# A change to a kernel

A Trainium2 kernel in raw Bass. Each change is traced through the code before it is run; then its result is given, and at the end why.

## The inputs

From the reference program:

~~~python
D_MODEL = 2048
BATCH = 1
SEQ = 256
DEPTH = 1
RET_HEADS = 4
RET_HEAD_DIM = 256
RET_WIDTH = RET_HEADS * RET_HEAD_DIM
RET_CHUNK = 128
RET_ROPE_THETA = 10000.0
MOBA_HEADS = 8
MOBA_HEAD_DIM = 128
MOBA_WIDTH = MOBA_HEADS * MOBA_HEAD_DIM
MOBA_BLOCK = 256
MOBA_TOPK = 3
MOBA_Q_CHUNK = 64
ROPE_THETA = 500000.0
ROT_DIM = MOBA_HEAD_DIM // 4
D_FF = 5632
CONV_WIDTH = 3
EPS = 1e-6
IN_SIZES = (RET_WIDTH, RET_WIDTH, RET_WIDTH, RET_WIDTH,
            MOBA_WIDTH, MOBA_WIDTH, MOBA_WIDTH,
            D_MODEL, D_MODEL)
IN_TOTAL = sum(IN_SIZES)
BRANCH_WIDTH = 1024
N_BRANCH = 3
A_HEADS = 8
A_KV_HEADS = 2
A_HEAD_DIM = 128
A_WIDTH = A_HEADS * A_HEAD_DIM
IDX_HEADS = 16
IDX_DIM = 64
TOPK_MAX = 256
IDX_SCALE = (IDX_DIM ** -0.5) * (IDX_HEADS ** -0.5)
A_SCALE = A_HEAD_DIM ** -0.5
B_HEADS = 8
B_Q_RANK = 512
B_KV_RANK = 256
B_NOPE = 128
B_ROPE = 64
B_QK_DIM = B_NOPE + B_ROPE
B_V = 128
B_WIDTH = B_HEADS * B_V
B_SCALE = B_QK_DIM ** -0.5
ROPE_THETA_2 = 10000.0
def setup_inputs(seed=0):
    out = dict(first_inputs(seed))
    for name, value in second_inputs(seed + 1).items():
        if name != "x":
            out[name + "_2"] = value
    return out
def setup_inputs(seed=0):
    import zlib
    import numpy as np
    out = dict(_drawn_inputs(seed))
    spreads = {}
    factors = {'ret_norm_w': 3.061,
     'conv_b': 6.304,
     'norm_g_2': 5.932,
     'mem_norm_g_2': 8.0,
     'a_q_norm_g_2': 8.0,
     'a_k_norm_g_2': 8.0,
     'b_q_lat_norm_g_2': 8.0,
     'b_kv_lat_norm_g_2': 8.0,
     'b_q_norm_g_2': 8.0,
     'b_k_norm_g_2': 8.0,
     'c_q_norm_g_2': 8.0,
     'c_k_norm_g_2': 8.0}
    for name, (base, spread) in spreads.items():
        noise = np.random.default_rng([zlib.crc32(name.encode()), seed]).standard_normal(out[name].shape)
        drawn = base * np.exp(spread * noise) if base else spread * noise
        out[name] = __import__('jax').numpy.asarray(drawn.astype(out[name].dtype))
    for name, factor in factors.items():
        out[name] = (out[name] * factor).astype(out[name].dtype)
    return out
~~~

## The kernel

This version passes the check below. Parts that the changes do not touch are left out, as marked.

~~~python
from contextlib import ExitStack
import concourse.bass as bass
import numpy as np
from concourse import mybir
F32 = mybir.dt.float32
F32R = mybir.dt.float32r
I32 = mybir.dt.int32
ALU = mybir.AluOpType
ACT = mybir.ActivationFunctionType
AX_X = mybir.AxisListType.X
ds = bass.ds
P = 128
D = 2048
S = 256
T = S // P
FF = 5632
CH = 512
GK = 2
KT = D // P
# ... lines 20 to 25 left out
NCH = D // CH
GD = KT // GK
# ... lines 28 to 36 left out
PHASES = [
    ("moba_proj", 6 * GD, 6), ("ret_proj", 8 * GD, 8), ("merge_moba", NCH * (GD + GW), 2 * NCH),
    ("gates_ret", NCH * GD, NCH), ("up_ret", NCH * GW, NCH), ("out1", NCH * GD, NCH), ("mem0", GD, 1),
# ... lines 40 to 50 left out
PAR = {}
# ... lines 52 to 57 left out
NPAR = _columns(PAR, ("attn", KT), ("ffn", KT), ("norm2", KT), ("mem", KT), ("ret", 8), ("aq", 1), ("ak", 1),
                ("lat", 6), ("cq", 2), ("ck", 2), ("bqn", 1), ("bkn", 1), ("brope", 128), ("conv", 4 * NFT), ("rel", 32))
# ... lines 60 to 114 left out
        self.wait, self.sem, self.total, self.k, self.i, self.per = wait, sem, 0, 0, 0, 0
# ... lines 116 to 119 left out
    def enter(self, i, per):
        self.total, self.k, self.i, self.per = self.total + self.k, 0, i, per
    def leave(self, n):
        assert self.k == self.per, (self.k, self.per)
        self.total, self.k, self.i, self.per = self.total + n * self.per, 0, 0, 0
def build(nc, x_in, mem_in, w_stream, params, final_w, pos_pack, constants, out):
    with ExitStack() as ctx:
        def sem(name):
            return ctx.enter_context(nc.semaphore(name))
        START = DMA_SCRATCH + P
        cursor = [START]
        def take(nbytes):
            at = cursor[0]
            cursor[0] += nbytes
            return at
        def sb(name, shape, dt, at):
            return nc.alloc_sbuf_tensor_at(name, shape, dt, offset=at)
        KB = 1024
        at_x, at_ht, at_pa, at_pb, at_u2 = take(16 * KB), take(32 * KB), take(36 * KB), take(16 * KB), take(16 * KB)
        at_u0, at_u1 = take(16 * KB), take(16 * KB)
        X = sb("X", [P, T, D], F32, at_x)
        HT = sb("HT", [P, KT, 2, S], F32R, at_ht)
        PA = sb("PA", [P, T, 4096], F32, at_pa)
        PAC = sb("PAC", [P, 8, T, CH], F32, at_pa)
        PB = sb("PB", [P, T, D], F32, at_pb)
# ... lines 145 to 150 stand in the diff
        SGX = sb("SGX", [P, NCH * T * CH], F32, at_sgx)
        QB = sb("QB", [P, T, 1536], F32, at_pa)
        KVB = sb("KVB", [P, T, 2048], F32, at_u0)
        U = [sb("U0", [P, 8, 2, S], F32R, at_u0), sb("U1", [P, 8, 2, S], F32R, at_u1),
             sb("U2", [P, 8, 2, S], F32R, at_u2)]
        ACTT = sb("ACTT", [P, FT, 2, S], F32R, at_u0)
        FINALW = sb("FINALW", [P, D], F32, at_u0 + 8 * KB)
        FU = sb("FU", [P, FT, S + 2], F32, at_u1)
        FC = sb("FC", [P, FT, S], F32, at_u1 + 4160)
        FY = sb("FY", [P, 2, S], F32, at_u1 + 4160 + 4 * KB)
        FA = sb("FA", [P, FT, S], F32, at_pa + 16 * KB)
        FP = sb("FP", [P, FT, S], F32, at_pa + 20 * KB)
        DECAY = sb("DECAY", [P, 4, CAUS], F32, at_u2 + 8 * KB)
        CKV = sb("CKV", [P, T, 2 * W], F32, at_sgx)
        JUNK = sb("JUNK", [P, T, D], F32, at_u1)
        BIAS = sb("BIAS", [P, REL_HEADS, CAUS], F32, at_u2)
        BIASL = sb("BIASL", [P, REL_HEADS, CAUS], F32, at_u1)
        LATT = sb("LATT", [P, 6, 2, S], F32R, at_sgx + 4 * KB)
        SG = {"merge_moba": sb("SG_MOBA", [P, T, CH], F32, at_u2), "merge_c": sb("SG_C", [P, T, CH], F32, at_u2 + 12 * KB),
              "merge_a": sb("SG_A", [P, T, CH], F32, at_pa + 12 * KB)}
        TMP = sb("TMP", [P, T, CH], F32, at_pa + 16 * KB)
        SQQ = sb("SQQ", [P, T, 1536], F32, at_x)
        SQK = sb("SQK", [P, T, 8, P], F32, at_pa + 12 * KB)
        QK = sb("QK", [P, 2, T, 256], F32, at_x)
        QKT = sb("QKT", [P, 2, 2, S], F32, at_x + 4 * KB)
# ... lines 176 to 180 left out
        ANG = sb("ANG", [P, 2, T, 32], F32, at_u1)
        ANGI = sb("ANGI", [P, T * 32], I32, at_u1 + KB)
# ... lines 183 to 204 left out
        MSC = sb("MSC", [P, T, NCH], F32, take(32))
        MST = sb("MST", [P, 2, T, 8], F32, take(128))
# ... lines 207 to 216 left out
            o, n = CON[name]
            return CONST[0:rows, o:o + n]
        def par(name, k=0, n=1):
            o = k + PAR[name][0]
            return PARAM[:, ds(o, n)]
        def gate_chunk(col):
            return SGX[:, ds(col * T, T * CH)].rearrange("p (t n) -> p t n", t=T)
        ident = con("ident")
        IK, IW, KV_LAT, KPE = slice(0, 64), 64, slice(80, 336), slice(336, 400)
        PB_KV, PB_Z, PB_KPE = slice(512, 768), 768, slice(768 + W, 768 + W + 64)
        def rows(dram):
            return dram.rearrange("(t p) d -> p t d", p=P)
        raw_landed = [sem(f"raw_landed{s}") for s in range(RING)]
        hi_split = sem("hi_split")
        lo_split = sem("lo_split")
        group_used = sem("group_used")
        prod_free = sem("prod_free")
        ffn_free = sem("ffn_free")
        ffn_copied = sem("ffn_copied")
        ffn_sum = sem("ffn_sum")
        ffn_conv = sem("ffn_conv")
        ffn_silu = sem("ffn_silu")
        ffn_prod = sem("ffn_prod")
        ffn_hi = sem("ffn_hi")
# ... lines 241 to 246 stand in the diff
        warm_ready = sem("warm_ready")
        attn_loaded = sem("attn_loaded")
        par_loaded = sem("par_loaded")
        pos_loaded = sem("pos_loaded")
        norm_ms = sem("norm_ms")
        norm_rstd = sem("norm_rstd")
        norm_rows = sem("norm_rows")
        x_sq = sem("x_sq")
        tr_done = sem("tr_done")
        tr_hi = sem("tr_hi")
        tr_lo = sem("tr_lo")
        qk_raw = sem("qk_raw")
        qk_ms = sem("qk_ms")
        qk_fixed = sem("qk_fixed")
        qk_tr = sem("qk_tr")
        qkt_ready = sem("qkt_ready")
        scores = sem("scores")
        maxima = sem("maxima")
        probs = sem("probs")
        pt_done = sem("pt_done")
        pt_ready = sem("pt_ready")
        pv_done = sem("pv_done")
        o_ms = sem("o_ms")
        o_rstd = sem("o_rstd")
# ... lines 271 to 291 left out
        x_back = sem("x_back")
        idx_fixed = sem("idx_fixed")
        idx_tr = sem("idx_tr")
        idx_ready = sem("idx_ready")
        idx_dots = sem("idx_dots")
        idx_relu = sem("idx_relu")
        idx_sum = sem("idx_sum")
        sel_ready = sem("sel_ready")
        a_ms = sem("a_ms")
        bq_sq = sem("bq_sq")
        bk_sq = sem("bk_sq")
        bq_ms = sem("bq_ms")
        bk_ms = sem("bk_ms")
        lat_ms = sem("lat_ms")
        lat_rstd = sem("lat_rstd")
        lat_rows = sem("lat_rows")
        half_done = sem("half_done")
        out_ready = sem("out_ready")
        out_stored = sem("out_stored")
        dve_chain = sem("dve_chain")
        pool_chain = sem("pool_chain")
        act_chain = sem("act_chain")
        pool_held = sem("pool_held")
        block = ctx.enter_context(nc.Block())
        MOBA = dict(d=[128], causal=True, dv=128, scale=128 ** -0.5, u=1)
# ... lines 317 to 323 stand in the diff
            return [k for k in range(2 * q + 2 if q else 0, 2 * q + 4) if k < KT]
        PAIRS = 8
        TOPK_AT = 2 * PAIRS + 2
        def h3_tiles(p):
            return range(3 * p - 26 if p > 9 else 0, min(3 * p - 23, KT)) if p >= 9 else ()
        def merged_tiles(p):
            c, r = p // GW - 1, p % GW
            return [4 * c + 2 * (r - 1), 4 * c + 2 * (r - 1) + 1] if r in (1, 2) and c >= 0 else []
        @block.sync
        def _(sp):
            stream = w_stream.rearrange("g p (k n) -> g p k n", k=GK)
            def load(g, g_index, slot):
                sp.dma_start(RAW[:, slot], stream[g_index].rearrange("g p k n -> (g p) k n")).then_inc(raw_landed[slot], 16)
            for g in range(RING):
                cols = slice(g * CH, (g + 1) * CH)
                sp.dma_start(X[:, :, cols], rows(x_in)[:, :, cols]).then_inc(x_first[g], 16)
                load(g, ds(g, 1), g)
            with sp.Fori(1, GROUPS // RING) as r:
                for s in range(RING):
                    sp.wait_ge(lo_split, r * RING + (s + 1 - RING))
                    load(None, ds(r * RING + s, 1), s)
            for g in range(GROUPS // RING * RING, GROUPS):
                sp.wait_ge(lo_split, g + 1 - RING)
                load(g, ds(g, 1), g % RING)
        @block.gpsimd
        def _(pool):
# ... lines 350 to 362 left out
            def rotate(x1, x2, cos, sin, t1, t2, last_sem):
# ... lines 364 to 367 left out
                link(pool.tensor_tensor(x1, x1, t1, ALU.subtract))
# ... lines 369 to 387 left out
            with pool.Fori(0, 4) as h:
# ... lines 389 to 391 left out
                for a in range(2):
# ... lines 393 to 397 left out
                    link(pool.tensor_tensor(y1, y1, tmp, ALU.subtract))
# ... lines 399 to 411 left out
            with pool.Fori(0, NCH) as i:
                for seg in range(3):
# ... lines 414 to 416 left out
                    pool.tensor_tensor(DI[:], q, k, ALU.subtract).then_inc(dist_ready, 1)
# ... lines 418 to 436 left out
            with pool.Fori(0, 2) as i:
                for p in range(4):
                    hold(idx_tr, At(1 + p, i, 4).count())
                    src = PAC[:, ds(i + 5, 1), :, p * P:(p + 1) * P].rearrange("p a t d -> p (a t) d")
                    pool.tensor_copy(QK[:, 0, :, 0:P], src).then_inc(idx_fixed, 1)
# ... lines 442 to 467 left out
            with pool.Fori(0, 4) as i:
# ... lines 469 to 481 left out
                gains = par("brope", 0, 128).rearrange("p (a d) -> p a d", a=2).unsqueeze(2).broadcast_to([P, 2, T * 2, 64])
# ... lines 483 to 489 left out
        def _(pe):
# ... lines 491 to 506 left out
            def product(g, n, j, nq, left, steps=None, before=None, cols=CH):
                pe.wait_ge(prod_free, n.count(1))
                for q in range(nq):
                    if before:
                        before(j + q)
                    rows_product(g, n.base, j + q, q, nq, left, cols)
                    if steps:
                        steps(j + q)
            def products(name, parts, i, steps=None, before=None):
                per = sum(nq for nq, _ in parts)
                j = 0
                for m, (nq, left) in enumerate(parts):
                    g, n = At(GROUP0[name], i, per), At(PROD0[name] + m, i, len(parts))
                    product(g, n, j, nq, left, (lambda p: steps(i, p)) if steps else None, before)
                    j += nq
            def product_loop(name, iters, parts, steps=None, first=0):
                with pe.Fori(first, iters) as i:
                    products(name, parts, i, steps)
            def straight(name, count, nq, left, steps=None, before=None):
                for m in range(count):
                    product(At(GROUP0[name]), At(PROD0[name] + m), m * nq, nq, left, steps, before)
            def transposes(name, src, ks):
                for k in ks:
                    at = TR[name] + k
                    if at >= 4:
                        pe.wait_ge(tr_lo, at - 3)
                    for t in range(T):
                        ins = pe.transpose(PS[:, 4 + at % 4, t * P:(t + 1) * P], src[:, t, k * P:(k + 1) * P], ident)
                    ins.then_inc(tr_done, 1)
            def as_it_arrives(name, src):
                def before(q):
# ... lines 538 to 540 left out
                    transposes(name, src, pairs_ahead(q))
                    pe.wait_ge(tr_lo, TR[name] + 2 * q + 2)
                return before
# ... lines 544 to 600 left out
            def first_group():
                pe.wait_ge(x_first[0], 16)
                transposes("h1", X, pairs_ahead(0))
# ... lines 604 to 610 left out
                pe.wait_ge(tr_lo, GK)
# ... lines 612 to 621 left out
            arriving = as_it_arrives("h1", X)
# ... lines 623 to 647 left out
                                    OH[:, k.base % 2, 4 * b:4 * b + 4, :].rearrange("p q s -> p (q s)"), start=True, stop=True)
                ins.then_inc(bias_done, 1)
            pe.wait_ge(rel_lo, 1)
            product_loop("gates_ret", 2, [(GD, HT)] * 2, bias_step)
            pe.wait_ge(head_out, RET0 + 4 + 1)
            def up_steps(name, chunks_before):
                def steps(p):
                    if merged_tiles(p):
                        if name == "merged1":
                            pe.wait_ge(bias_copied, NBIAS + 1)
                        pe.wait_ge(merged_ready, chunks_before + p // GW)
                        transposes(name, MERGED[name], merged_tiles(p))
                return steps
            def out_steps(name, chunks_before):
                def steps(p):
                    if p in (1, 2):
                        pe.wait_ge(merged_ready, chunks_before + NCH)
                        transposes(name, MERGED[name], merged_tiles(NCH * GW + p))
                def before(p):
                    if p in (0, 6):
                        pe.wait_ge(tr_lo, TR[name] + (12 if p == 0 else KT))
                return steps, before
            straight("up_ret", NCH, GW, U[0], up_steps("merged1", 0))
            steps, before = out_steps("merged1", 0)
            def mem0_steps(p):
# ... lines 673 to 685 stand in the diff
                pe.wait_ge(ffn_free, u.count(1))
                for q in range(GD):
                    if before:
                        before(q)
                    def body(slot):
                        late = q == 0 and products_before is not None
                        for fs in ((2, 3), (0, 1)) if late else (range(FT),):
                            if late and 0 in fs:
                                pe.wait_ge(prod_free, 2 + products_before)
                            for kk in range(GK):
                                k = q * GK + kk
                                for f in fs:
                                    pe.matmul(PS[:, half + f, :], WH[:, slot, kk, f * P:(f + 1) * P], HT[:, k, :, :],
                                              start=k == 0, stop=False, skip_group_check=True)
                                for f in fs:
                                    ins = pe.matmul(PS[:, half + f, 0:S], WL[:, slot, kk, f * P:(f + 1) * P], HT[:, k, 0, :],
                                                    start=False, stop=k == KT - 1, skip_group_check=True)
                        return ins
                    group(g, j + q, body)
            def ffn_down(g, u, j, blk, products_before=None):
                for c in range(NCH):
                    v = At(u.base + c // 2, u.i, u.per)
                    if c % 2 == 0:
                        pe.wait_ge(ffn_free, v.count(1))
                    if c == 0:
# ... lines 711 to 726 left out
            def h2_rest(q):
                if q < 4:
                    pe.wait_ge(norm_rows, 3)
                    transposes("h2", ROWS, [8 + 2 * q, 9 + 2 * q])
                pe.wait_ge(tr_lo, TR["h2"] + 2 * q + 2)
# ... lines 732 to 739 left out
            straight("mem1", 1, GD, MEMT)
            ffn_down(At(GROUP0["ffn_down"]), At(4 * FB - 2), 0, At(FB - 1), PROD0["mem2"])
            pe.wait_ge(ffn_free, 2 + 4 * FB - 1)
            def h3_steps(p):
                if p == 9:
                    pe.wait_ge(norm_rows, 5)
                transposes("h3", ROWS, h3_tiles(p))
            straight("mem2", 2, GD, MEMT, h3_steps)
            pe.wait_ge(tr_lo, TR["h3"] + KT)
# ... lines 749 to 776 left out
            def latent_tiles(_, p):
                if 3 <= p < 6:
                    pe.wait_ge(lat_rows, 1)
                    transposes("lat", PB, [2 * p - 6, 2 * p - 5])
# ... lines 781 to 787 left out
            pe.wait_ge(tr_lo, TR["lat"] + 6)
# ... lines 789 to 856 left out
            straight("up_b", NCH, GW, U[2], up_steps("merged2", NCH))
            steps, before = out_steps("merged2", NCH)
            straight("out2", NCH - 1, GD, HT, steps, before)
# ... lines 860 to 877 left out
        def _(act):
            ch = Chain(act.wait_ge, act_chain)
            link = ch.link
            def split(g, j):
# ... lines 882 to 884 left out
                act.activation(WH[:, g.slot(j)], RAW[:, g.slot(j)], ACT.Copy).then_inc(hi_split, 1)
            def evacuate(n, end, dst):
                act.wait_ge(group_used, end)
                pair = 2 * (n.base % 2)
                act.activation(dst, PS[:, pair:pair + 2, :], ACT.Copy).then_inc(prod_free, 1)
            def evacuations(name, g, i, p, per_iter, dst, func=ACT.Copy, x_scale=False):
                if p % GD == GD - 1:
# ... lines 892 to 895 left out
                    o = dst(i * (per_iter * CH) + c * CH if n.per else c * CH)
# ... lines 897 to 900 left out
            def scaled_by_x(o, pair, func):
                for t in range(T):
                    ins = act.activation(o[:, t], PS[:, pair + t, :], func, scale=XR[:, t:t + 1])
                return ins
            def project(name, iters, dst, steps=None, links=0, first=0, func=ACT.Copy):
                with act.Fori(first, iters) as i:
                    ch.enter(i, links)
                    g = At(GROUP0[name], i, 2 * GD)
                    for p in range(2 * GD):
                        split(g, p + RING)
                        evacuations(name, g, i, p, 2, dst, func, name in ("moba_proj", "ret_proj", "gates_ret"))
                        if steps:
                            steps(i, p)
                ch.leave(iters - first)
            def mean_squares(pairs, scale, done, junk=None):
                for n, (src, acc) in enumerate(pairs):
                    o = junk if junk is not None else PS[:, 4:8, :].rearrange("p b n -> p (b n)")
                    ins = act.activation(o, src, ACT.Square, scale=scale, accum_out=acc)
# ... lines 919 to 921 left out
            def transposed(name, dst, ks, gain):
                for k in ks:
                    at = TR[name] + k
                    act.wait_ge(tr_done, at + 1)
                    act.activation(dst[:, k, 0, :], PS[:, 4 + at % 4, 0:S], ACT.Copy,
                                   scale=par(gain, k) if gain else 1.0).then_inc(tr_hi, 1)
            def head_transpose(br, H, gains, parts=2):
                act.wait_ge(qk_tr, H.count(2))
                for a in range(parts):
                    whole = len(set(br["d"])) == 1 and not gains
                    for c, n in enumerate([P] if whole else br["d"]):
                        w = S * len(br["d"]) if whole else S
                        dst = QKT[:, a].rearrange("p c s -> p (c s)")[0:n, c * S:c * S + w]
                        ins = act.activation(dst, PS[0:n, 4 + a, c * S:c * S + w], ACT.Copy,
                                             scale=par(gains[a], c) if gains and c < PAR[gains[a]][1] else 1.0)
# ... lines 937 to 943 left out
            def head_probs(br, H):
                act.wait_ge(pt_done, H.count(1))
                n = CAUS if br["causal"] else 512
                act.activation(PT[:, 0:n], PS[:, 7, 0:n], ACT.Copy).then_inc(pt_ready, 1)
            def head_output(br, H, h):
                act.wait_ge(ot_done, H.count(1))
                nd = br["dv"] // P
                for c in range(nd):
                    dst = U[br["u"]][:, ds(h * nd + c, 1), 0, :]
                    ins = act.activation(dst, PS[:, 5:6, c * S:(c + 1) * S], ACT.Copy,
                                         scale=par("ret", h * nd + c) if br is RET else 1.0)
# ... lines 955 to 963 left out
            act.dma_start(PARAM[:, 0:KT], params[:, 0:KT]).then_inc(attn_loaded, 16)
# ... lines 965 to 967 left out
            act.activation(JK[:, 0:2], JK[:, 0:2], ACT.Copy)
# ... lines 969 to 972 left out
            transposed("h1", HT, pairs_ahead(0)[0:2], "attn")
            split(At(0), 0)
            transposed("h1", HT, pairs_ahead(0)[2:], "attn")
            split(At(0), 1)
            for q in range(1, GD):
                for j in range(SPLIT_FIRST[q - 1] + 1, SPLIT_FIRST[q] + 1):
                    split(At(0), j)
                transposed("h1", HT, pairs_ahead(q), "attn")
            g = At(GROUP0["moba_proj"])
            for p in range(GD - 1, 2 * GD):
                if p >= GD:
                    split(g, p + RING)
                if p == GD - 1:
                    act.dma_start(CONST[:, NFIRST:NCON], constants[:, NFIRST:NCON]).then_inc(tables_loaded, 16)
                    act.dma_start(PARAM[:, KT:], params[:, KT:]).then_inc(par_loaded, 16)
                    act.dma_start(POSI[:], pos_pack[:, POSN:POSN + 2]).then_inc(pos_loaded, 16)
                    act.dma_start(DECAY[:].rearrange("p h n -> p (h n)"), constants[:, NCON:]).then_inc(decay_loaded, 16)
                if p in (GD, GD + 1):
# ... lines 991 to 993 left out
                    ins = act.activation(JUNK[:, t, :], X[:, t, :], ACT.Square, scale=D ** -0.5, accum_out=XR[:, t:t + 1])
                    if t:
                        ins.then_inc(norm_ms, 1)
                if p in (GD + 3, 2 * GD - 1):
# ... lines 998 to 1000 left out
                    scaled_by_x(MQKV[:, :, c * CH:(c + 1) * CH], 2 * c, ACT.Copy).then_inc(prod_free, 1)
            act.wait_ge(par_loaded, 16)
            act.activation(REL[:, 0, :], par("rel", 0, 32), ACT.Copy).then_inc(rel_hi, 1)
            act.wait_ge(ang_ready, 1)
            act.wait_ge(tables_loaded, 16)
            for a in range(2):
                act.activation(ROPE[:, 1, a], ANG[:, 0], ACT.Sin)
                ins = act.activation(ROPE[:, 0, a], ANG[:, 1], ACT.Sin, scale=-1.0, bias=con("hpi"))
# ... lines 1009 to 1018 left out
            def merge(name, iters, chunks, links=0, steps=None):
                per = chunks * (GD + GW)
                with act.Fori(0, iters) as i:
                    ch.enter(i, links)
                    g = At(GROUP0[name], i, per)
                    for p in range(per):
                        split(g, p + RING)
                        if steps:
                            steps(i, p)
# ... lines 1028 to 1050 left out
            def bias_step(i, p):
# ... lines 1052 to 1057 left out
                act.activation(BE[:].rearrange("p (b q) s -> p b (q s)", b=2), PS[0:64, 4:6, :], ACT.Copy).then_inc(bias_copied, 1)
# ... lines 1059 to 1061 left out
            act.dma_start(MEMR[:], rows(mem_in)).then_inc(mem_loaded, 16)
            project("gates_ret", 2, gate_chunk, bias_step, func=ACT.Sigmoid)
            for p in range(NCH * GW):
                split(At(GROUP0["up_ret"]), p + RING)
                if p == 1:
                    act.wait_ge(bias_stored, 16 * (NBIAS + 1))
                if p % GW == 1:
                    cols = slice(p // GW * CH, (p // GW + 1) * CH)
                    act.dma_start(X[:, :, cols], rows(x_in)[:, :, cols]).then_inc(x_loaded, 16)
                transposed("merged1", HT, merged_tiles(p), None)
                if p == 3:
                    act.wait_ge(mem_loaded, 16)
                    for t in range(T):
                        ins = act.activation(JUNK[:, t, :], MEMR[:, t, :], ACT.Square, scale=D ** -0.5, accum_out=MS[:, t:t + 1])
                    ins.then_inc(norm_ms, 1)
            def chunk_squares(c):
                act.wait_ge(prod_free, 2 + PROD0["out1"] + c + 1)
                if c == 0:
                    act.wait_ge(norm_ms, 2)
                for t in range(T):
                    ins = act.activation(JUNK[:, t, c * CH:(c + 1) * CH], X[:, t, c * CH:(c + 1) * CH], ACT.Square,
                                         scale=D ** -0.5, accum_out=MSC[:, t, c:c + 1])
                return ins
            for p in range(NCH * GD):
                split(At(GROUP0["out1"]), p + RING)
                if p in (1, 2):
# ... lines 1088 to 1095 stand in the diff
                g = At(GROUP0["mem0"])
                evacuations("mem0", g, 0, p, 1, lambda c: CKV[:, :, c:c + CH])
                split(g, p + RING)
                if p == 0:
                    chunk_squares(NCH - 1).then_inc(x_sq, 1)
                if p >= 4:
                    transposed("h2", HT, [2 * p - 8, 2 * p - 7], "ffn")
            def up_copy(u, end, f, tile):
                act.wait_ge(group_used, end)
                if tile.per or tile.base >= FT:
                    act.wait_ge(ffn_sum, tile.count(1 - FT))
                act.activation(FC[:, f, :], PS[:, 4 * (u.base % 2) + f, 0:S], ACT.Copy).then_inc(ffn_copied, 1)
            def silu(tile, f, blk):
                act.wait_ge(ffn_conv, tile.count(1))
                act.activation(FA[:, f, :], FY[:, f % 2, :], ACT.Silu).then_inc(ffn_silu, 1)
            def block_hi(blk, end):
                act.wait_ge(ffn_prod, blk.count(1))
                if end is not None:
                    act.wait_ge(group_used, end)
                act.activation(ACTT[:, :, 0, :], FP[:], ACT.Copy).then_inc(ffn_hi, 1)
            g0 = GROUP0["ffn"]
            for p in range(2 * GD):
                if p < 4:
                    transposed("h2", HT, [8 + 2 * p, 9 + 2 * p], "ffn")
                split(At(g0), p + RING)
# ... lines 1121 to 1146 left out
            for p in range(2 * GD):
# ... lines 1148 to 1152 left out
                if p in (4, 5):
                    act.wait_ge(x_done, p - 2)
                    ins = act.activation(PS[:, 4:8, :].rearrange("p b n -> p (b n)"), X[:, p - 4, :], ACT.Square,
                                         scale=D ** -0.5, accum_out=MST[:, 0, 0, p - 4:p - 3])
# ... lines 1157 to 1163 left out
                transposed("h3", HT, h3_tiles(p), "norm2")
# ... lines 1165 to 1183 left out
            with act.Fori(0, 4) as i:
                ch.enter(i, 3)
                g = At(GROUP0["a_proj"], i, 2 * GD)
                for p in range(2 * GD):
                    split(g, p + RING)
                    if p % GD == GD - 1:
                        c = p // GD
                        dst = PAC[:, ds(i * 2 + c, 1)].rearrange("p a t n -> p (a t) n")
                        evacuate(At(PROD0["a_proj"] + c, i, 2), g.count(p + 1), dst)
# ... lines 1193 to 1197 left out
            def index_step(p):
                if p % 2 and p // 2 < PAIRS:
                    act.wait_ge(idx_tr, p // 2 + 2)
                    if p == 1:
                        act.activation(QKT[:, 1, 0, :], PS[:, 5, 0:S], ACT.Copy)
                    act.activation(QKT[:, 0, 0, :], PS[:, 4, 0:S], ACT.Copy).then_inc(idx_ready, 1)
# ... lines 1204 to 1211 left out
                elif p > TOPK_AT:
                    for src, acc in squares[4 * (p - TOPK_AT - 1):4 * (p - TOPK_AT)]:
                        link(act.activation(JK[:, 0:P], src, ACT.Square, scale=P ** -0.5, accum_out=acc))
            def latent_squares(t):
                act.activation(JUNK[:, t, 0:512], PB[:, t, 0:512], ACT.Square, scale=512 ** -0.5, accum_out=MS[:, t:t + 1])
                act.activation(JUNK[:, t, 512:768], PAC[:, 7, t, KV_LAT], ACT.Square, scale=1 / 16.0, accum_out=MS[:, 2 + t:3 + t])
                return act.activation(JUNK[:, t, 768:832], PAC[:, 7, t, KPE], ACT.Square, scale=192 ** -0.5,
# ... lines 1219 to 1231 left out
            def gates_b(name, chunk, count, steps=None):
                for p in range(count * GD):
                    split(At(GROUP0[name]), p + RING)
                    evacuations(name, At(GROUP0[name]), 0, p, count, lambda c: gate_chunk(chunk * CH + c), ACT.Sigmoid)
                    if steps:
                        steps(p)
            def latent_steps(p):
                if p == 2:
                    act.activation(PB[:, :, PB_Z:PB_Z + W], PB[:, :, PB_Z:PB_Z + W], ACT.Silu).then_inc(gate_ready, 1)
                elif 3 <= p < 6:
                    transposed("lat", LATT, [2 * p - 6, 2 * p - 5], "lat")
# ... lines 1243 to 1250 left out
            scale = 192 ** -0.5
            def square_q(c):
                act.wait_ge(prod_free, 2 + n0 + c + 1)
                cols = slice(c * CH, (c + 1) * CH)
                return act.activation(SQQ[:, :, cols], QB[:, :, cols], ACT.Square, scale=scale)
            def square_k(c):
                act.wait_ge(prod_free, 2 + n0 + 3 + c + 1)
                src = KVB[:, :, c * CH:(c + 1) * CH].rearrange("p t (h d) -> p t h d", h=2)[:, :, :, 0:P]
                return act.activation(SQK[:, :, 2 * c:2 * c + 2, :], src, ACT.Square, scale=scale)
# ... lines 1260 to 1276 left out
            def b_step(i, p):
                H = At(B0, i, 1)
                if p == 1:
                    act.wait_ge(qk_tr, H.count(2))
                    act.activation(BQT[:, 0:2, :], PS[:, 4, :].rearrange("p (r s) -> p r s", r=2), ACT.Copy, scale=par("bqn"))
                    act.activation(BQT[:, 2:4, :], PS[:, 5, :].rearrange("p (r s) -> p r s", r=2), ACT.Copy, scale=par("bkn"))
                    act.activation(BQT[:, 4:6, :], PS[:, 6, :].rearrange("p (a s) -> p a s", a=2), ACT.Copy).then_inc(qkt_ready, 1)
# ... lines 1284 to 1290 left out
                elif p == 6:
                    act.wait_ge(pt_done, H.count(1))
                    act.activation(BPT[:], PS[:, 4:6, 0:CAUS], ACT.Copy).then_inc(pt_ready, 1)
                elif p == 9:
                    act.wait_ge(ot_done, H.count(1))
                    act.activation(U[2][:, ds(i * 2, 2), 0, :], PS[:, 7, :].rearrange("p (r s) -> p r s", r=2),
                                   ACT.Copy).then_inc(ot_hi, 1)
# ... lines 1298 to 1301 left out
            for p in range(NCH * GW):
                split(At(GROUP0["up_b"]), p + RING)
                transposed("merged2", HT, merged_tiles(p), None)
            for p in range(NCH * GD):
                if p + RING < NCH * GD:
                    split(At(GROUP0["out2"]), p + RING)
                if p in (1, 2):
                    transposed("merged2", HT, merged_tiles(NCH * GW + p), None)
# ... lines 1310 to 1319 left out
        def _(dve):
            ch = Chain(dve.wait_ge, dve_chain)
            link = ch.link
            def split(g, j):
                dve.wait_ge(hi_split, g.count(j + 1))
                s = g.slot(j)
                dve.tensor_tensor(WL[:, s], RAW[:, s], WH[:, s].bitcast(F32), ALU.subtract).then_inc(lo_split, 1)
            def stream(name, iters, per, steps=None, first=0):
                with dve.Fori(first, iters) as i:
                    for p in range(per):
                        split(At(GROUP0[name], i, per), p + RING)
                        if steps:
                            steps(i, p)
            def scaled_rows(dst, src, t, gain=None, cols=slice(0, D), inv=MS):
                if gain is None:
                    return dve.tensor_scalar(dst[:, t, cols], src[:, t, cols], inv[:, t:t + 1], None, ALU.mult)
                return dve.scalar_tensor_tensor(out=dst[:, t, cols], in0=src[:, t, cols], scalar=MS[:, t:t + 1],
                                                in1=gain, op0=ALU.mult, op1=ALU.mult)
            def rows_by_halves(n):
                dve.wait_ge(norm_rstd, n)
                for cols in (slice(0, D // 2), slice(D // 2, D)):
                    for t in range(T):
                        ins = scaled_rows(ROWS, X, t, cols=cols)
                    ins.then_inc(norm_rows, 1)
            def transposed(name, dst, ks, gain):
                for k in ks:
                    at = TR[name] + k
                    dve.wait_ge(tr_hi, at + 1)
                    hi, ps = dst[:, k, 0, :].bitcast(F32), PS[:, 4 + at % 4, 0:S]
                    if gain:
                        ins = dve.scalar_tensor_tensor(out=dst[:, k, 1, :], in0=ps, scalar=par(gain, k), in1=hi,
                                                       op0=ALU.mult, op1=ALU.subtract)
                    else:
                        ins = dve.tensor_tensor(dst[:, k, 1, :], ps, hi, ALU.subtract)
                    ins.then_inc(tr_lo, 1)
            def head_scores(br, H, M, h):
# ... lines 1356 to 1361 left out
                if br["causal"]:
                    mask = BIAS[:, ds(h, 1), :].rearrange("p a n -> p (a n)") if br is ASP else con("mask")
                    link(dve.scalar_tensor_tensor(out=SC[:, 0:CAUS], in0=PS[:, 6, 0:CAUS], scalar=br["scale"], in1=mask,
                                                  op0=ALU.mult, op1=ALU.add))
                    cut, end = P, CAUS
                else:
                    link(dve.tensor_scalar(SC[:], PS[:, 6, :], br["scale"], None, ALU.mult))
# ... lines 1369 to 1389 left out
            def head_output(br, H, h):
                dve.wait_ge(ot_hi, H.count(1))
                nd = br["dv"] // P
                for c in range(nd):
# ... lines 1394 to 1396 left out
                    if br is RET:
                        ins = dve.scalar_tensor_tensor(out=lo, in0=ps, scalar=par("ret", h * nd + c), in1=hi,
                                                       op0=ALU.mult, op1=ALU.subtract)
                    else:
                        ins = dve.tensor_tensor(lo, ps, hi, ALU.subtract)
# ... lines 1402 to 1410 left out
            transposed("h1", HT, pairs_ahead(0)[0:2], "attn")
            split(At(0), 0)
            transposed("h1", HT, pairs_ahead(0)[2:], "attn")
            split(At(0), 1)
            for q in range(1, GD):
                for j in range(SPLIT_FIRST[q - 1] + 1, SPLIT_FIRST[q] + 1):
                    split(At(0), j)
                transposed("h1", HT, pairs_ahead(q), "attn")
# ... lines 1419 to 1421 left out
            dve.tensor_tensor(REL[:, 1, :], par("rel", 0, 32), REL[:, 0, :].bitcast(F32), ALU.subtract).then_inc(rel_lo, 1)
# ... lines 1423 to 1450 left out
            def merge(name, iters, chunks, merged, links=0, steps=None):
                add = name == "merge_a"
                per = chunks * (GD + GW)
                with dve.Fori(0, iters) as i:
                    ch.enter(i, links)
                    g = At(GROUP0[name], i, per)
                    for p in range(per):
                        split(g, p + RING)
                        if steps:
                            steps(i, p)
# ... lines 1461 to 1476 left out
            merge("merge_moba", NCH, 1, MERGED["merged1"], 0, ret_step)
# ... lines 1478 to 1494 left out
            ch.leave(2)
            def up_chunk(name, merged, c):
                n, end = PROD0[name] + c, GROUP0[name] + (c + 1) * GW
                cols = slice(c * CH, (c + 1) * CH)
                dve.wait_ge(group_used, end)
                ps = PS[:, 2 * (n % 2):2 * (n % 2) + 2, :]
                gated = gate_chunk(c * CH)
                dve.tensor_tensor(gated, ps, gated, ALU.mult).then_inc(prod_free, 1)
                dve.wait_ge(prod_free, 2 + n + 1)
                dve.tensor_tensor(merged[:, :, cols], merged[:, :, cols], gated, ALU.add).then_inc(merged_ready, 1)
            dve.wait_ge(prod_free, 2 + PROD0["up_ret"])
            for p in range(NCH * GW):
                split(At(GROUP0["up_ret"]), p + RING)
                transposed("merged1", HT, merged_tiles(p), None)
                if p % GW == GW - 1:
                    up_chunk("up_ret", MERGED["merged1"], p // GW)
                if p in (8, 12):
                    dve.wait_ge(norm_rstd, 2)
                    ins = scaled_rows(MEMR, MEMR, p // 4 - 2)
                    if p == 12:
                        ins.then_inc(norm_rows, 1)
            def residual(name, p):
                c = p // GD
                n = PROD0[name] + c
# ... lines 1519 to 1531 stand in the diff
                split(At(GROUP0["mem0"]), p + RING)
                if p == 1:
                    dve.wait_ge(x_sq, 1)
                    dve.tensor_reduce(MS[:, 0:T], MSC[:], AX_X, ALU.add).then_inc(norm_ms, 1)
                    link(dve.memset(FU[:, :, 0:2], 0.0))
                if p == 2:
                    rows_by_halves(3)
                if p >= 4:
                    transposed("h2", HT, [2 * p - 8, 2 * p - 7], "ffn")
            def up_sums(u, tile):
                for f in range(FT):
                    dve.wait_ge(ffn_copied, tile.count(f + 1))
                    dve.tensor_tensor(FU[:, f, 2:S + 2], PS[:, 4 * (u.base % 2) + f, S:2 * S], FC[:, f, :], ALU.add).then_inc(ffn_sum, 1)
                dve.wait_ge(ffn_sum, tile.count(FT))
                dve.sem_inc(ffn_free, 1)
            def conv(f, tile, feature, silu_done):
                z, y = FU[:, f, :], FY[:, f % 2, :]
                if silu_done is not None:
                    dve.wait_ge(ffn_silu, silu_done)
                link(dve.tensor_scalar(y, z[:, 2:S + 2], par("conv", feature * 4 + 2), par("conv", feature * 4 + 3),
                                       ALU.mult, ALU.add))
                link(dve.scalar_tensor_tensor(out=y, in0=z[:, 1:S + 1], scalar=par("conv", feature * 4 + 1), in1=y,
                                              op0=ALU.mult, op1=ALU.add))
                dve.scalar_tensor_tensor(out=y, in0=z[:, 0:S], scalar=par("conv", feature * 4), in1=y,
                                         op0=ALU.mult, op1=ALU.add).then_inc(ffn_conv, 1)
# ... lines 1557 to 1562 left out
            def block_lo(blk):
                dve.wait_ge(ffn_hi, blk.count(1))
                dve.tensor_tensor(ACTT[:, :, 1, :], FP[:], ACTT[:, :, 0, :].bitcast(F32), ALU.subtract).then_inc(ffn_lo, 1)
# ... lines 1566 to 1573 left out
            for p in range(2 * GD):
                if p < 4:
                    transposed("h2", HT, [8 + 2 * p, 9 + 2 * p], "ffn")
# ... lines 1577 to 1617 left out
            for p in range(2 * GD):
# ... lines 1619 to 1622 left out
                if p == 6:
                    dve.wait_ge(norm_rstd, 5)
                    for t in range(T):
                        scaled_rows(ROWS, X, t, inv=MST[:, 0, 0]).then_inc(norm_rows, 1)
                transposed("h3", HT, h3_tiles(p), "norm2")
# ... lines 1628 to 1645 left out
            def topk_round(r):
                src = left
                if r == 0:
                    src = masked
                    link(dve.tensor_tensor(masked[:, 0:CAUS], PT[:, 0:CAUS], con("mask"), ALU.add))
                for t, cols in halves:
                    ins = dve.max(M8[:, t, :], src[:, cols])
                link(ins)
                for t, cols in halves:
                    ins = dve.match_replace(left[:, cols], M8[:, t, :], src[:, cols], TAKEN)
# ... lines 1656 to 1658 left out
            for p in range(3 * GD):
                split(At(GROUP0["b_proj"]), p + RING)
                if p % 2 and 3 <= p < TOPK_AT:
                    k = (p - 3) // 2
                    dve.wait_ge(idx_relu, k + 2)
                    for j, src in enumerate((SC, PR)):
                        for t, cols in halves:
                            w = PAC[:, 7, t, IW + 2 * k + j:IW + 2 * k + j + 1]
                            ins = dve.scalar_tensor_tensor(out=PT[:, cols], in0=src[:, cols], scalar=w, in1=PT[:, cols],
# ... lines 1668 to 1678 left out
            for p in range(GD):
# ... lines 1680 to 1686 left out
                if 3 <= p < 6:
                    transposed("lat", LATT, [2 * p - 6, 2 * p - 5], "lat")
# ... lines 1689 to 1701 left out
            merge("merge_c", 2, 2, MERGED["merged2"], 4 * 2, a_step)
# ... lines 1703 to 1714 left out
            def b_step(i, p):
# ... lines 1716 to 1732 left out
                elif p == 9:
                    dve.wait_ge(ot_hi, H.count(1))
                    u = U[2][:, ds(i * 2, 2)]
                    dve.tensor_tensor(u[:, :, 1, :], PS[:, 7, :].rearrange("p (r s) -> p r s", r=2), u[:, :, 0, :].bitcast(F32),
                                      ALU.subtract).then_inc(head_out, 1)
            merge("merge_a", NCH, 1, MERGED["merged2"], 2, b_step)
# ... lines 1739 to 1741 left out
            for p in range(NCH * GW):
                split(At(GROUP0["up_b"]), p + RING)
                transposed("merged2", HT, merged_tiles(p), None)
                if p % GW == GW - 1:
                    up_chunk("up_b", MERGED["merged2"], p // GW)
            dve.wait_ge(x_back, 16)
            for p in range(NCH * GD):
                if p + RING < NCH * GD:
                    split(At(GROUP0["out2"]), p + RING)
                if p in (1, 2):
                    transposed("merged2", HT, merged_tiles(NCH * GW + p), None)
# ... lines 1753 to 1765 left out
def lay_out(x):
# ... lines 1767 to 1784 left out
    mem = groups_of(x["w_mem_kv_2"][0])
    put(mem[0:1])
    for b in range(FB + 1):
# ... lines 1788 to 1790 left out
        else:
            put(mem[1:2])
        if b:
            put(groups_of(down[(b - 1) * CH:b * CH]))
    put(mem[2:4])
# ... lines 1796 to 1811 left out
    def par(name, value):
        o, n = PAR[name]
        pack[:, o:o + n] = value
    def columns(v):
        return v.reshape(-1, P).T
    par("attn", columns(x["attn_norm_w"]))
    par("ffn", columns(x["ffn_norm_w"]))
    par("norm2", columns(x["norm_g_2"]))
    par("mem", columns(x["mem_norm_g_2"]))
    par("ret", columns(x["ret_norm_w"]))
    par("aq", columns(x["a_q_norm_g_2"]))
    par("ak", columns(x["a_k_norm_g_2"]))
    par("lat", np.concatenate([columns(x["b_q_lat_norm_g_2"]), columns(x["b_kv_lat_norm_g_2"])], 1))
    par("cq", columns(x["c_q_norm_g_2"]))
    par("ck", columns(x["c_k_norm_g_2"]))
    par("bqn", x["b_q_norm_g_2"][:, 0:P].T)
    par("bkn", x["b_k_norm_g_2"][:, 0:P].T)
    par("brope", np.concatenate([x["b_q_norm_g_2"][:, P:], x["b_k_norm_g_2"][:, P:]], 1))
    taps = np.concatenate([x["conv_w"][0], x["conv_b"]], 0)
    par("conv", taps.reshape(4, NFT, P).transpose(2, 1, 0).reshape(P, -1))
# ... lines 1832 to 1834 left out
    par("rel", table)
# ... lines 1836 to 1858 left out
~~~

## The check

Each version is built for the chip and then run in the instruction-level simulator with its race detector on. The run must end, and the outputs must be finite and agree with the reference within bounds. A version can fail by a data race, a semaphore race, a deadlock, NaN or inf, wrong values, a read of memory that it has not written, or a refusal by the build. The simulator fills memory that was never written with NaN and refuses most reads of bytes that still belong to an earlier tile.

## Change 1, to the kernel above

~~~diff
--- before.py
+++ after.py
@@ -145,6 +145,7 @@
         ROWS = sb("ROWS", [P, T, D], F32, at_pa)
         MEMR = sb("MEMR", [P, T, D], F32, at_pa + 16 * KB)
         MEMT = sb("MEMT", [P, KT, 2, S], F32R, at_pb)
+        MEMX = sb("MEMX", [P, KT, S], F32, at_u1)
         MQKV = sb("MQKV", [P, T, 3 * W], F32, at_pb)
         MERGED = {"merged1": sb("MERGED1", [P, T, D], F32, at_pb), "merged2": sb("MERGED2", [P, T, D], F32, at_pa + 20 * KB)}
         at_sgx = take(16 * KB)
@@ -241,6 +242,9 @@
         ffn_lo = sem("ffn_lo")
         x_first = [sem(f"x_first{c}") for c in range(NCH)]
         x_loaded = sem("x_loaded")
+        mem_turned = sem("mem_turned")
+        mem_hi = sem("mem_hi")
+        mem_lo = sem("mem_lo")
         con_loaded = sem("con_loaded")
         tables_loaded = sem("tables_loaded")
         decay_loaded = sem("decay_loaded")
@@ -317,7 +321,7 @@
         RET = dict(d=[128, 128], causal=True, dv=256, scale=None, u=0)
         CMEM = dict(d=[128, 128], causal=False, dv=256, scale=256 ** -0.5, u=0)
         ASP = dict(d=[128], causal=True, dv=128, scale=128 ** -0.5, u=1)
-        TR = {"h1": 0, "merged1": 16, "mem": 32, "h2": 48, "h3": 64, "lat": 80, "merged2": 86}
+        TR = {"h1": 0, "merged1": 16, "h2": 32, "h3": 48, "lat": 64, "merged2": 70}
         BIAS_AT = (2, 4, 7, 10, 12, 15)
         SPLIT_FIRST = (1, 2, 3, 5, 6, 7, 8, 11)
         def pairs_ahead(q):
@@ -673,13 +677,8 @@
                 if p >= 4:
                     pe.wait_ge(norm_rows, 2)
                     transposes("h2", ROWS, [2 * p - 8, 2 * p - 7])
-            def out1_steps(p):
-                steps(p)
-                if 4 <= p < 4 + KT:
-                    pe.wait_ge(norm_rows, 1)
-                    transposes("mem", MEMR, [p - 4])
-            straight("out1", NCH, GD, HT, out1_steps, before)
-            pe.wait_ge(tr_lo, TR["mem"] + KT)
+            straight("out1", NCH, GD, HT, steps, before)
+            pe.wait_ge(mem_lo, KT)
             straight("mem0", 1, GD, MEMT, mem0_steps)
             def ffn_up(g, u, j, before=None, products_before=None):
                 half = 4 * (u.base % 2)
@@ -1088,8 +1087,11 @@
                     transposed("merged1", HT, merged_tiles(NCH * GW + p), None)
                 if p == 3:
                     act.dma_start(FINALW[:], final_w.partition_broadcast(P)).then_inc(fw_loaded, 16)
-                if 4 <= p < 4 + KT:
-                    transposed("mem", MEMT, [p - 4], "mem")
+                if 20 <= p < 28:
+                    act.wait_ge(mem_turned, 16)
+                    for k in (2 * p - 40, 2 * p - 39):
+                        act.activation(MEMT[:, k, 0, :], MEMX[:, k], ACT.Copy,
+                                       scale=par("mem", k)).then_inc(mem_hi, 1)
                 if p % GD == 1 and p > GD:
                     chunk_squares(p // GD - 1)
             for p in range(GD):
@@ -1519,13 +1521,23 @@
                 dve.wait_ge(group_used, GROUP0[name] + p + 1)
                 o = X[:, :, c * CH:(c + 1) * CH]
                 return dve.tensor_tensor(o, PS[:, 2 * (n % 2):2 * (n % 2) + 2, :], o, ALU.add)
+            def turn_memory(a, b):
+                src = MEMR[32 * a:32 * a + 32].rearrange("p t (k d) -> p t k d", k=KT)[:, :, :, 32 * b:32 * b + 32]
+                dst = MEMX[32 * b:32 * b + 32].rearrange("p k (t s) -> p t k s", t=T)[:, :, :, 32 * a:32 * a + 32]
+                dve.transpose(dst, src).then_inc(mem_turned, 1)
             dve.wait_ge(x_loaded, 16 * NCH)
             for p in range(NCH * GD):
                 split(At(GROUP0["out1"]), p + RING)
                 if p in (1, 2):
                     transposed("merged1", HT, merged_tiles(NCH * GW + p), None)
-                if 4 <= p < 4 + KT:
-                    transposed("mem", MEMT, [p - 4], "mem")
+                if 4 <= p < 20:
+                    dve.wait_ge(norm_rows, 1)
+                    turn_memory((p - 4) // 4, (p - 4) % 4)
+                if 20 <= p < 28:
+                    for k in (2 * p - 40, 2 * p - 39):
+                        dve.wait_ge(mem_hi, k + 1)
+                        dve.scalar_tensor_tensor(out=MEMT[:, k, 1, :], in0=MEMX[:, k], scalar=par("mem", k),
+                                                 in1=MEMT[:, k, 0, :].bitcast(F32), op0=ALU.mult, op1=ALU.subtract).then_inc(mem_lo, 1)
                 if p % GD == GD - 1:
                     residual("out1", p).then_inc(prod_free, 1)
             for p in range(GD):
~~~

### Trace

1. Hunks, in order.
 - `MEMX` is added: [P, 16, 256] F32, 16 KB per partition at `at_u1`.
 - Semaphores `mem_turned`, `mem_hi`, `mem_lo` are added.
 - `TR` drops "mem" and renumbers h2 to 32, h3 to 48, lat to 64, merged2 to 70.
 - PE drops the 16 MEMR transposes in out1, with their `norm_rows` wait. The wait before mem0 becomes `mem_lo >= KT`.
 - ACT, out1 p = 20..27: copies `MEMX[:, k]` times gain into `MEMT[:, k, 0]`, two k per step.
 - DVE, out1 p = 4..19: sixteen `turn_memory` calls, MEMR to MEMX. At p = 20..27 it makes the low halves.

2. Are the turn indices right? For a=1, b=2, src takes partitions 32..63 and, for every t and k, d = 64..95. Its shape is [32, 2, 16, 32]. dst takes partitions 64..95 and s = 32..63 in each (t, k), shape [32, 2, 16, 32]. A 32x32 block transpose puts row 32+i, feature 64+j at partition 64+j, column 32+i, which is the wanted layout. (p-4)//4 and (p-4)%4 cover all 16 pairs over p = 4..19. Both sides are SBUF, F32, in 32x32 blocks, as the Trainium skill's VectorE page gives for the DVE transpose. That page does not settle 4-byte elements or this many free dims; nothing printed refuses them. There is one tensor input, so the two-quadrant hang does not apply.

3. Counts. `mem_turned` reaches 16 after p = 19, and ACT waits for 16 at p = 20. ACT adds `mem_hi` for k = 0,1 at p = 20, for 8,9 at p = 24 and for 14,15 at p = 27. DVE waits k+1 each time, last 16. `mem_lo` ends at 16 = KT. ACT at p = 20 needs DVE p = 19, which needs only ACT's p = 19 split, so no cycle appears in the printed waits.

4. `TR`. Each removed base was a block of 16, a multiple of 4, so `4 + at % 4` keeps the banks. h2 starts at 32 = 16 + KT, so PE, ACT and DVE counts stay contiguous. All printed later waits use `TR[name]`.

5. Is MEMR ready without PE's wait? DVE scales its halves in up_ret at p = 8 and 12, the latter with `norm_rows`, and turning begins with `dve.wait_ge(norm_rows, 1)`. The second half is closed by that wait. The half scaled at p = 8 was issued earlier on the same engine, so the waited increment of p = 12 covers it too. MEMR at `at_pa + 16 * KB` is apart from ROWS at `at_pa`.

6. MEMT destination: 32 KB from `at_pb`, over PB and u2. MERGED1 is last transposed at out1 p = 2, and the MEMT writes now come at p = 20, later than before. Nothing new is exposed there.

7. MEMX source: who else touches `at_u1` between p = 4 and p = 27? `JUNK = sb("JUNK", [P, T, D], F32, at_u1)` is exactly the same 16 KB. Of the earlier uses, the MEMR squares into JUNK precede `norm_ms`, `norm_rstd` and hence `norm_rows`. Those squares are behind.
 Within out1, however, ACT still runs `if p % GD == 1 and p > GD: chunk_squares(p // GD - 1)`, with GD = 8: p = 9 gives c = 0, p = 17 gives c = 1, p = 25 gives c = 2. Each writes `JUNK[:, t, c * CH:(c + 1) * CH]`, bytes 8192t + 2048c, 2 KB long, on all 128 partitions. `MEMX[:, k]` is at 1024k. So c = 0 overwrites k = 0,1 and 8,9; c = 1 overwrites k = 2,3 and 10,11; c = 2 overwrites k = 4,5 and 12,13.

8. Are these writes ordered against the turns? At p = 9 ACT waits `prod_free >= 2 + PROD0["out1"] + 1`, supplied by `residual("out1", 7)`, and `norm_ms >= 2`. That places it after DVE's p = 7. DVE at p = 8 issues turn (1,0), writing partitions 0..31, all k, columns 32..63 of each t; at p = 9 it issues turn (1,1).
 Does anything hold ACT's squares behind these? `mem_turned` is first waited on by ACT at p = 20. ACT's split of group p + RING depends on a load, which waits for `lo_split` RING groups back, not for turn (1,0). Part of split's wait lines is left out; a WH slot reuse wait would be on PE's use of older groups, not on these turns.
 Does anything hold the turns behind the squares? DVE's split at p = 9 needs only ACT's split at p = 9, which ACT issues before the squares; p = 8 needs even less. So two engines write `MEMX[0:32, 0, 32:64]` (JUNK t = 0, c = 0) with no order. p = 17 repeats it against turns at p = 16 and 17.

9. Could the ordered part still give right values? No. At p = 9 the squares destroy the a = 0 columns of k = 0,1,8,9, turned at p = 4..7 and never rewritten. At p = 25 ACT has copied k = 10,11 and then squares over k = 12,13, which it reads at p = 26. DVE at p = 26 reads the same bytes. On a chip MEMT would thus be finite but wrong in several k, feeding the mem products.

10. The rest. `link(dve.memset(FU[:, :, 0:2], 0.0))` at mem0 p = 1 lies over MEMX, but DVE's reads precede its p = 31 residual, which DVE's `x_sq` wait covers through `chunk_squares(NCH - 1)`, and ACT's were signalled by `mem_hi`. `chunk_squares(NCH - 1)` in mem0 waits for the p = 31 residual, after DVE's last MEMX read. FINALW is at `at_u0 + 8 * KB`, apart.

11. Weighing. Index arithmetic, counters and banks hold. The fault is the alias of MEMX and JUNK. Its first meeting is the unordered pair of writes around out1 p = 8 and 9, which the detector should report before outputs are compared. On a chip wrong values are certain behind it. The forecast is a data race.

Verdict before the run: it fails with a data race (chance of passing: 3 in 100).

### Result

The version failed with a data race.

~~~text
RaceCondition: Single-core race (core 0)
WRITE(JUNK_76) without proper synchronization with prior op WRITE(MEMX_57) which is DVE instruction #386, but this WRITE is only synchronized with DVE instructions through #384.
Prior Instruction I-10948 : DVE StreamTranspose wait:S[norm_rows]>=1 out=[dt.float32@MEMX_57_set+32:[[4096, 32], [128, 2], [256, 16], [1, 32]]] in=[dt.float32@MEMR_55_set+131072:[[4096, 32], [128, 32], [1, 32]]]  update:S[mem_turned]++1
Current Instruction I-8396 : ACT Activation wait:S[norm_ms]>=2 out=[dt.float32@JUNK_76_set:[[4096, 128], [1, 512]], dt.float32@MSC_117_set:[[8, 128], [1, 1]]] in=[dt.float32@X_49_set:[[4096, 128], [1, 512]], 0, 0.02209708691207961, 0] func=ActivationFunctionType.Square 
~~~

## Trying a fix

Steps 7 and 8 found this: the ACT Square on `JUNK_76`, waiting `norm_ms` >= 2, is `chunk_squares(0)`; the DVE StreamTranspose to `MEMX_57`, #386, is a turn, while ACT covers DVE only through #384. `MEMX` needs 16 KB apart from `JUNK`; `at_sgx` likely lies idle throughout out1.

~~~diff
--- before.py
+++ after.py
@@ -146,8 +146,8 @@
         MEMR = sb("MEMR", [P, T, D], F32, at_pa + 16 * KB)
         MEMT = sb("MEMT", [P, KT, 2, S], F32R, at_pb)
-        MEMX = sb("MEMX", [P, KT, S], F32, at_u1)
         MQKV = sb("MQKV", [P, T, 3 * W], F32, at_pb)
         MERGED = {"merged1": sb("MERGED1", [P, T, D], F32, at_pb), "merged2": sb("MERGED2", [P, T, D], F32, at_pa + 20 * KB)}
         at_sgx = take(16 * KB)
+        MEMX = sb("MEMX", [P, KT, S], F32, at_sgx)
         SGX = sb("SGX", [P, NCH * T * CH], F32, at_sgx)
         QB = sb("QB", [P, T, 1536], F32, at_pa)
~~~

`MEMX` fills exactly the 16 KB at `at_sgx`, so no space is added. Its last gates are read by DVE's `up_chunk`, before `merged_ready` and the merged1 transposes. `CKV` is first written at mem0 p = 7, after `group_used`, which follows PE's `mem_lo` wait. Squares stay in `JUNK`, now apart. The remaining risks are a left-out user of `at_sgx` during out1 and the transpose's own element order, neither yet shown by a result; a pass is likely. Chance of passing: 86 in 100.

The patched version passed the check.

The run confirms that moving `MEMX` to `at_sgx` cures the reported race; it ran in the simulator, not on a chip. The squares and turns now write separate bytes, without an added wait, and the whole change is kept. That `at_sgx` is idle in out1 was partly a guess at left-out lines, as was the `group_used` wait ahead of `CKV`, since the wait lines of `evacuations` are not printed.

## Why change 1 failed

Two names at one offset are one piece of memory, so where two engines touch the same bytes under either name and at least one writes, waits must order the two accesses; program order inside each engine orders nothing between ScalarE and VectorE. The original kernel had the same squares, but no printed line kept live data in JUNK's bytes during out1; the transposed memory waited in PSUM.

On a chip the fault would do harm: the code orders neither write, and the Trainium skill's overview calls unsynchronized access by independent engines a real hazard. Even in order, the squares overwrite turned columns that are read later (not run).

The trace in hindsight. Steps 7 and 8 decided it, and both hold. Step 2 left open whether the DVE transpose takes 4-byte elements and several free dims; the message shows it built as StreamTranspose on float32, and the patched version settles its values in the simulator only. Step 8 rested partly on split's left-out wait lines; the message bears out that they gave no order. The wrong values of step 9 were never run, and the patched version lacks that fault, since MEMX no longer overlaps JUNK. Step 10 looked at the old place of MEMX; in the patched version the memset of FU lies apart from it, and the later write to compare is that of CKV.

To carry over. When a new buffer is placed by hand at an existing offset, list every other name whose bytes overlap it, scratch outputs such as JUNK included. Their earlier uses must be ordered before the new buffer's first write, and no write under another name may fall between a write of the new buffer and the last read of what it wrote.
